# A change to a kernel

A Trainium2 kernel in raw Bass. Each change is traced through the code before it is run; then its result is given, and at the end why.

## The inputs

From the reference program:

~~~python
D_MODEL = 2048
BATCH = 1
SEQ = 256
DEPTH = 1
DEC_BATCH = 8
DEC_SEQ = 1
PAST_LEN = 256
PAGE_SIZE = 128
N_META = 16
SB_HEADS = 16
SB_HEAD_DIM = 64
D_ATTN = SB_HEADS * SB_HEAD_DIM
SB_SCALE = SB_HEAD_DIM ** -0.5
SB_BIAS_INIT = -7.0
Q_BLOCK = 128
D_CONV = D_MODEL // 2
CONV_WIDTH = 31
PEER_HEADS = 8
PEER_N_KEYS = 128
PEER_N_EXPERTS = PEER_N_KEYS * PEER_N_KEYS
PEER_QUERY_DIM = 256
PEER_HALF = PEER_QUERY_DIM // 2
PEER_TOPK = 16
PEER_TOKEN_CHUNK = 128
IN_COLS = 3 * D_ATTN + 2 * D_CONV + 2 * D_MODEL
SPLITS = (D_ATTN, 2 * D_ATTN, 3 * D_ATTN, 3 * D_ATTN + 2 * D_CONV, 3 * D_ATTN + 2 * D_CONV + D_MODEL)
RMS_EPS = 1e-6
LN_EPS = 1e-5
kernel_name = "hybrid_stickbreak_conformer_peer_step"
_drawn_inputs = setup_inputs
def setup_inputs(seed: int = 0) -> dict:
    key = jax.random.key(seed)
    ks = jax.random.split(key, 24)
    n_pages = PAST_LEN // PAGE_SIZE
    n_used = DEC_BATCH * n_pages
    n_pool = n_used + (n_used + 3) // 4
    f32 = jnp.float32
    def nrm(k, shape, scale):
        return jax.random.normal(k, shape, f32) * scale
    page_table = jax.random.permutation(ks[0], n_pool)[:n_used].reshape(DEC_BATCH, n_pages).astype(jnp.int32)
    return {
        'x_prompt': nrm(ks[1], (BATCH, SEQ, D_MODEL), 1.0),
        'x_sample': nrm(ks[2], (DEC_BATCH, DEC_SEQ, D_MODEL), 1.0),
        'cache_k': nrm(ks[3], (DEPTH, n_pool, PAGE_SIZE, SB_HEADS, SB_HEAD_DIM), 1.0),
        'cache_v': nrm(ks[4], (DEPTH, n_pool, PAGE_SIZE, SB_HEADS, SB_HEAD_DIM), 1.0),
        'state_conv': nrm(ks[5], (DEPTH, DEC_BATCH, CONV_WIDTH - 1, D_CONV), 0.5),
        'page_table': page_table,
        'meta_tokens': nrm(ks[6], (N_META, D_MODEL), 1.0),
        'norm_mix_g': 1.0 + nrm(ks[7], (DEPTH, D_MODEL), 0.02),
        'w_in': nrm(ks[8], (DEPTH, D_MODEL, IN_COLS), D_MODEL ** -0.5),
        'sb_bias': SB_BIAS_INIT + nrm(ks[22], (DEPTH, SB_HEADS), 0.1),
        'w_dw': nrm(ks[9], (DEPTH, CONV_WIDTH, D_CONV), CONV_WIDTH ** -0.5),
        'b_dw': nrm(ks[10], (DEPTH, D_CONV), 0.02),
        'conv_ln_g': 1.0 + nrm(ks[11], (DEPTH, D_CONV), 0.02),
        'conv_ln_b': nrm(ks[12], (DEPTH, D_CONV), 0.02),
        'w_branch_attn': nrm(ks[13], (DEPTH, D_ATTN, D_MODEL), D_ATTN ** -0.5),
        'w_branch_conv': nrm(ks[14], (DEPTH, D_CONV, D_MODEL), D_CONV ** -0.5),
        'w_out': nrm(ks[15], (DEPTH, D_MODEL, D_MODEL), D_MODEL ** -0.5),
        'norm_ffn_g': 1.0 + nrm(ks[16], (DEPTH, D_MODEL), 0.02),
        'w_query': nrm(ks[17], (DEPTH, D_MODEL, PEER_HEADS * PEER_QUERY_DIM), D_MODEL ** -0.5),
        'sub_keys': nrm(ks[18], (DEPTH, 2, PEER_N_KEYS, PEER_HALF), PEER_HALF ** -0.5),
        'expert_u': nrm(ks[19], (DEPTH, PEER_N_EXPERTS, D_MODEL), D_MODEL ** -0.5),
        'expert_v': nrm(ks[20], (DEPTH, PEER_N_EXPERTS, D_MODEL), 0.5 * PEER_HEADS ** -0.5),
        'norm_final_g': 1.0 + nrm(ks[21], (D_MODEL,), 0.02),
    }
def setup_inputs(seed=0):
    import zlib
    import numpy as np
    out = dict(_drawn_inputs(seed))
    spreads = {}
    factors = {'cache_k': 3.058,
     'cache_v': 2.873,
     'sb_bias': 8.0,
     'b_dw': 3.749,
     'conv_ln_g': 4.952,
     'conv_ln_b': 5.439,
     'w_branch_attn': 2.854,
     'norm_ffn_g': 4.301,
     'norm_final_g': 2.759}
    for name, (base, spread) in spreads.items():
        noise = np.random.default_rng([zlib.crc32(name.encode()), seed]).standard_normal(out[name].shape)
        drawn = base * np.exp(spread * noise) if base else spread * noise
        out[name] = __import__('jax').numpy.asarray(drawn.astype(out[name].dtype))
    for name, factor in factors.items():
        out[name] = (out[name] * factor).astype(out[name].dtype)
    return out
~~~

## The kernel

This version passes the check below. Parts that the changes do not touch are left out, as marked.

~~~python
from contextlib import ExitStack
import concourse.bass as bass
from concourse import mybir
F32 = mybir.dt.float32
F32R = mybir.dt.float32r
U32 = mybir.dt.uint32
I32 = mybir.dt.int32
ACT = mybir.ActivationFunctionType
ALU = mybir.AluOpType
AX_X = mybir.AxisListType.X
P = 128
D = 2048
# ... lines 13 to 24 left out
NK = 128
RMS_EPS, LN_EPS = 1e-6, 1e-5
HALF = 8
QT = HALF // 2
RAW, SPLIT = 4, 4
AHEAD = 3
# ... lines 31 to 35 left out
PAIR_QRY = PAIR_OUT + T_QRY // 2
PAIR_U = PAIR_QRY + NK // 2
HEAD_SPLITS = 28
DEC_PAIRS = 3
SPARE_TILE = 80
GROUPS = (32, 16)
TG = sum(GROUPS)
TD = LIVE - TG
# ... lines 44 to 54 left out
def program(nc, ctx, weights, xT, gains, u_tiles, expert_v, v_rows, cache_k, cache_v, stateT, page_table, sb_bias,
          w_dwT, conv_vecs, sub_keysT, yT, kvT, conv_p, conv_s):
    at = {}
    base = 16512
    def place(name, offset, shape, dt=F32):
        size = 4
        for n in shape[1:]:
            size *= n
        t = nc.alloc_sbuf_tensor_at(name, shape, dt, offset=base + offset)
# ... lines 64 to 72 stand in the diff
    bias = place("bias", at["gain"], [P, HEADS])
    eps = place("eps", at["bias"], [P, 2])
    pages = place("pages", at["eps"], [P, DEC * PAGES], I32)
    page_f = place("page_f", at["pages"], [P, DEC * PAGES])
    part = place("part", at["page_f"], [P, 2])
# ... lines 78 to 95 left out
    assert at["poff"] <= early
    X = 38400
    assert early <= X
# ... lines 99 to 124 left out
    assert at["sd"] <= X + 11 * 1056 and at["qb1"] <= X + 16 * 1056
    ring = place("ring", X + 16 * 1056, [P, 4, DA])
    assert at["ring"] <= Y
# ... lines 128 to 133 left out
    assert at["vb"] <= at["x"]
# ... lines 135 to 148 left out
    zeros = place("zeros", at["tri16_r"], [P, TD])
    assert at["zeros"] <= 212800
    sp_lo = place("sp_lo", at["qkv"], [P, ZW + ZM], F32R)
    assert at["sp_lo"] <= Z
    epad = place("epad", at["stn"], [P, DEC * PAGES, 32])
    vm = [place("vm0", at["epad"], [P, DA]), place("vm1", at["z"], [P, DA])]
    assert at["vm0"] <= at["sp_hi"] and at["vm1"] <= at["e"]
# ... lines 156 to 162 left out
    acc2 = place("acc2", at["work2"], [P, LIVE])
    rstd2 = place("rstd2", at["acc2"], [P, LIVE])
    root2 = place("root2", at["rstd2"], [P, LIVE])
    tmp2 = place("tmp2", at["root2"], [P, LIVE])
# ... lines 167 to 173 stand in the diff
    Wf = scratch[:]
    spare = SPARE_TILE * LIVE
    offs = [spare]
    def carve(n):
# ... lines 178 to 180 left out
    sc_all = carve(RT * 2 * PH * NK).rearrange("p (t q n) -> p t q n", t=RT, q=2 * PH)
    sh = carve(RT * 2 * NK).rearrange("p (t q n) -> p t q n", t=RT, q=2)
    shd = carve(2 * NK).rearrange("p (t q n) -> p t q n", t=1, q=2)
# ... lines 184 to 194 left out
    assert Y + 4 * offs[0] <= W2
    gsel = carve(4 * PH * PK).rearrange("p (q t k) -> p q t k", q=2, t=2)
    SPARE_PAIR = spare // TD // 2
    assert offs[0] <= NK * LIVE
    qry = Wf[:, 26 * LIVE:28 * LIVE].rearrange("p (q n) -> p q n", q=2)
    skT = Wf[:, 28 * LIVE:28 * LIVE + 2 * NK].rearrange("p (q n) -> p q n", q=2)
    chosen = place("chosen", at["scratch"], [P, 3, TT, PH, PK])
    gidx = place("gidx", at["chosen"], [P, 3, TG], I32)
    assert at["gidx"] <= 212800
    x2 = place("x2", X, [P, KD, LIVE])
    whl = [place(f"whl{s}", (at["scratch"], at["W"])[s], [P, 2, 2, TD], F32R) for s in range(2)]
    assert at["whl0"] <= at["chosen"] and 3 * (at["whl1"] - at["W"]) <= at["wld"] - at["W"]
    fin = place("fin", at["x2"], [P, 4, LIVE])
    fin_r = place("fin_r", at["fin"], [P, 4, LIVE])
    half_sum = place("half_sum", at["x2"], [P, HALF, LIVE])
    assert at["half_sum"] <= at["fin_r"]
# ... lines 211 to 216 stand in the diff
    w_dram = nc.dram_tensor("w_spill", [NK, P, TD], F32, kind="Internal").ap()
    w_cells = w_dram.rearrange("n p (t o) -> (n p t) o", o=1)
    g_dram = nc.dram_tensor("g_spill", [TG, 3, PH * PK], F32, kind="Internal").ap()
    q_dram = nc.dram_tensor("q_spill", [DEC, DA], F32, kind="Internal").ap()
    x2_dram = nc.dram_tensor("x2_spill", [P, KD, LIVE], F32, kind="Internal").ap()
    def sem(name):
        return ctx.enter_context(nc.semaphore(name))
    raw_in = [[sem(f"raw_in{s}_{r}") for r in range(2)] for s in range(RAW)]
    hi_done, lo_done, mm_done = sem("hi_done"), sem("lo_done"), sem("mm_done")
# ... lines 226 to 235 left out
    def load_half(sp, c, s, src):
        for r in range(2):
            sp.wait_ge(hi_done, 2 * c + r + 1)
            sp.wait_ge(lo_done, 2 * c + r + 1)
            sp.dma_start(raw[:, s, QT * r:QT * r + QT].rearrange("p a b -> p (a b)"),
                         src[:, QT * P * r:QT * P * (r + 1)]).then_inc(raw_in[s][r], 16)
    def raw_quarter(k):
        return raw[:, k // 2 % RAW, QT * (k % 2):QT * (k % 2) + QT]
    def split_hi(act, q0, k):
        act.wait_ge(raw_in[k // 2 % RAW][k % 2], 2 * q0 + 16 * (k // (2 * RAW)) + 16)
        act.wait_ge(mm_done, q0 + k + 1)
        nc.scalar.copy(hi[k % SPLIT][:], raw_quarter(k)).then_inc(hi_done, 1)
    def split_lo(dve, q0, k):
        dve.wait_ge(hi_done, q0 + k + 2 * RAW + 1)
        dve.wait_ge(mm_done, q0 + k + 1)
        nc.vector.tensor_tensor(lo[k % SPLIT][:], raw_quarter(k), hi[k % SPLIT][:].bitcast(F32),
                                ALU.subtract).then_inc(lo_done, 1)
    def tile_done(eng, i, b):
        eng.wait_ge(mm_done, 8 * i + 4 * b + 4 + SPLIT)
    def quarter_products(pe, q0, k, out, rhs, first, n, start, stop):
        pe.wait_ge(hi_done, q0 + k + 2 * RAW + 1)
        for j in range(QT):
            a = hi[k % SPLIT][:, j]
            pe.matmul(out, a, rhs[0][:, first + j, 0:n], start=start and j == 0, stop=False)
            pe.matmul(out, a, rhs[1][:, first + j, 0:n], start=False, stop=False)
        pe.wait_ge(lo_done, q0 + k + 2 * RAW + 1)
        for j in range(QT):
            m = pe.matmul(out, lo[k % SPLIT][:, j], rhs[0][:, first + j, 0:n], start=False,
                          stop=stop and j == QT - 1)
        m.then_inc(mm_done, 1)
    def pe_tile(pe, i, b, rhs, n, bank=None):
        for r in range(4):
            quarter_products(pe, 8 * i, 4 * b + r, ps[:, b if bank is None else bank, 0:n], rhs, QT * r, n,
                             r == 0, r == 3)
    def pe_pairs(pe, first, last, rhs, n):
        with pe.Fori(first, last) as i:
# ... lines 272 to 274 left out
    def four(split, eng, i, b):
        for k in range(4 * b + AHEAD, 4 * b + AHEAD + 4):
            split(eng, 8 * i, k)
    def act_pairs(act, first, last, even, odd):
        with act.Fori(first, last) as i:
            for b, read in ((0, even), (1, odd)):
                four(split_hi, act, i, b)
# ... lines 282 to 301 left out
    def dve_rstd(dve, n, rt, rs, tp, nth, dim, e, at_bank=7):
        dve.wait_ge(root_ready, nth)
        vchain(nc.vector.reciprocal(rs[:, 0:n], rt[:, 0:n]))
        vchain(nc.vector.tensor_scalar(tp[:, 0:n], ps[:, at_bank, 0:n], 1.0 / dim, eps[:, e:e + 1], ALU.mult, ALU.add))
        vwait(dve)
        vchain(nc.vector.scalar_tensor_tensor(out=rt[:, 0:n], in0=rs[:, 0:n], scalar=-0.5, in1=rs[:, 0:n],
                                              op0=ALU.mult, op1=ALU.mult))
        vwait(dve)
        vchain(nc.vector.tensor_tensor(rt[:, 0:n], rt[:, 0:n], tp[:, 0:n], ALU.mult))
        vwait(dve)
        vchain(nc.vector.scalar_tensor_tensor(out=rs[:, 0:n], in0=rt[:, 0:n], scalar=1.5, in1=rs[:, 0:n],
                                              op0=ALU.add, op1=ALU.mult))
        vwait(dve)
    def norm_scaled(src, slots, s, j, g, rs, n):
        nc.vector.scalar_tensor_tensor(out=slots[:, s, 0:n], in0=src[:, j, 0:n],
                                       scalar=gain[:, g, j:j + 1] if isinstance(j, int) else gain[:, g, bass.ds(j, 1)],
                                       in1=rs[:, 0:n], op0=ALU.mult, op1=ALU.mult).then_inc(norm_ready, 1)
    def norm_hi_part(act, parts, slots, s, j, count, n):
        act.wait_ge(norm_ready, count + 1)
        nc.scalar.copy(parts[0][:, j, 0:n], slots[:, s, 0:n]).then_inc(norm_hi, 1)
    def norm_lo_part(dve, parts, slots, s, j, count, n):
        dve.wait_ge(norm_hi, count + 1)
        nc.vector.tensor_tensor(parts[1][:, j, 0:n], slots[:, s, 0:n], parts[0][:, j, 0:n].bitcast(F32),
                                ALU.subtract).then_inc(norm_lo, 1)
    def pe_tile_follow(pe, i, b, rhs, n, ready, count):
        for r in range(4):
            pe.wait_ge(ready, count + QT * (r + 1))
# ... lines 329 to 401 left out
    with nc.Block() as block:
        @block.sync
        def _(sp):
            def first_quarter(n):
                s, r = n // 2, n % 2
                sp.dma_start(raw[:, s, QT * r:QT * r + QT].rearrange("p a b -> p (a b)"),
                             a_halves[s][:, QT * P * r:QT * P * (r + 1)]).then_inc(raw_in[s][r], 16)
            sp.dma_start(gain[:], gains).then_inc(gain_in, 16)
            for c in range(4):
                sp.dma_start(x[:, QT * c:QT * c + QT], xT[:, QT * c:QT * c + QT]).then_inc(x_in[c], 16)
# ... lines 412 to 434 left out
        def _(pool):
# ... lines 436 to 441 left out
            nc.gpsimd.memset(ident[:], 0.0).then_inc(const_ready, 1)
# ... lines 443 to 464 left out
            def page(n):
                cache = cache_k if n < NP else cache_v
                nc.gpsimd.indirect_dma_start(
                    ring[:, n % 4, :], None, cache,
                    bass.IndirectOffsetOnAxis(ap=rows[:, n % NP:n % NP + 1], axis=0)).then_inc(page_in[n % 4], 16)
# ... lines 470 to 520 left out
        def _(act):
            act.sem_inc(hi_done, 2 * RAW)
# ... lines 523 to 534 left out
            def copy_out(b):
                def f(i):
                    nc.scalar.copy(qkv[:, 2 * i + b, :], ps[:, b, 0:NT]).then_inc(tile_free[b], 1)
# ... lines 538 to 541 left out
            def gate_out(i, b):
                nc.scalar.copy(gates[:, 2 * (i - PAIR_GLU) + b, :], ps[:, b, 0:LIVE]).then_inc(tile_free[b], 1)
# ... lines 544 to 618 left out
            for g in range(NG):
# ... lines 620 to 640 left out
                nc.scalar.copy(sp_hi[:], e[:]).then_inc(sp_parts, 1)
# ... lines 642 to 650 left out
                if g == NG - 1:
# ... lines 652 to 656 left out
                    nc.scalar.copy(at_p[0][:, 0:KA // 2], attn[:, 0:KA // 2]).then_inc(at_hi, 1)
# ... lines 658 to 660 left out
                if g == NG - 1:
                    act.wait_ge(o_done, NG + 1)
                    nc.scalar.copy(at_p[0][:, KA // 2:KA], attn[:, KA // 2:KA]).then_inc(at_hi, 1)
                out(t + 7)
        @block.tensor
        def _(pe):
            pe.sem_inc(o_done, 1)
            pe.sem_inc(mm_done, SPLIT)
# ... lines 669 to 725 left out
            def suffix_sums(g):
                parts = sp_hi, sp_lo
                pe.wait_ge(sp_parts, 2 * (g + 1))
                for b in range(2):
                    o = ps[:, 2 + b, :]
                    last = o.rearrange("p (i c) -> p i c", i=2)[:, :, P:256]
# ... lines 732 to 813 left out
        def _(dve):
            dve.sem_inc(lo_done, 2 * RAW)
            dve.sem_inc(glu_done, 1)
            dve.wait_ge(gain_in, 16)
            for c in range(4):
                dve.wait_ge(x_in[c], 16)
                for j in range(QT * c, QT * c + QT):
                    dve.wait_ge(raw_h_hi, j + 1)
                    nc.vector.scalar_tensor_tensor(out=h2[1][:, j, :], in0=x[:, j, 0:LIVE], scalar=gain[:, 0, j:j + 1],
                                                   in1=h2[0][:, j, :].bitcast(F32), op0=ALU.mult,
                                                   op1=ALU.subtract).then_inc(raw_h_lo, 1)
# ... lines 825 to 832 left out
            def add_squares(into, more, squares, sums):
# ... lines 834 to 836 left out
                nc.vector.tensor_tensor(sqs[:, into:into + QT, :], sqs[:, into:into + QT, :],
                                        sqs[:, more:more + QT, :], ALU.add).then_inc(x_sum, 1)
            for k in range(4):
                split_lo(dve, 0, AHEAD + k)
                j = KD - 4 + k
                nc.vector.tensor_tensor(sqs[:, j, :], x[:, j, :], x[:, j, :], ALU.mult).then_inc(x_sq_dve, 1)
# ... lines 843 to 898 left out
            def page_heads(S):
                dve.wait_ge(page_used, NP + 8 * S + 8)
                nc.vector.tensor_tensor(vm[S][:].rearrange("p (h d) -> p h d", h=HEADS),
                                        ps[:, 2 + 2 * S:4 + 2 * S, :].rearrange("p a (h d) -> p (a h) d", d=HD),
                                        spread(mk16[:], 2, HD), ALU.mult).then_inc(vm_ready, 1)
# ... lines 904 to 916 left out
            def first_tap(c):
                nc.vector.tensor_scalar(yc[:, c, 0:SEQ], cv[:, c, META:META + SEQ], dw[:, c, 0:1],
                                        cvec[:, 0, c:c + 1], ALU.mult, ALU.add).then_inc(tap_done, 1)
# ... lines 920 to 1014 left out
            def softplus_lo(g):
                dve.wait_ge(sp_parts, 2 * g + 1)
                nc.vector.tensor_tensor(sp_lo[:], e[:], sp_hi[:].bitcast(F32), ALU.subtract).then_inc(sp_parts, 1)
# ... lines 1018 to 1032 left out
            for t in range(GATE_TILES):
# ... lines 1034 to 1044 left out
                elif t - 1 in Z_AFTER or t - 1 in O_AFTER:
# ... lines 1046 to 1063 left out
                    if t == GATE_TILES - 1:
                        dve.wait_ge(at_hi, 2)
                        nc.vector.tensor_tensor(at_p[1][:, KA // 2:KA], attn[:, KA // 2:KA],
                                                at_p[0][:, KA // 2:KA].bitcast(F32), ALU.subtract).then_inc(at_lo, 1)
# ... lines 1068 to 1089 left out
                if t == GATE_TILES - 3:
                    dve.wait_ge(at_hi, 1)
                    nc.vector.tensor_tensor(at_p[1][:, 0:KA // 2], attn[:, 0:KA // 2],
                                            at_p[0][:, 0:KA // 2].bitcast(F32), ALU.subtract).then_inc(at_lo, 1)
# ... lines 1094 to 1138 left out
    def mid_scalar(act):
# ... lines 1140 to 1143 left out
        for m in range(32):
# ... lines 1145 to 1162 left out
            if m in (23, 25):
                js = slice(KC // 2 * ((m - 23) // 2), KC // 2 * ((m - 23) // 2 + 1))
                act.wait_ge(silu_done, KC)
                nc.scalar.copy(cv_p[0][:, js], yc[:, js]).then_inc(cv_hi, 1)
        with act.Fori(PAIR_CV, PAIR_BR) as i:
            for b in range(2):
# ... lines 1169 to 1171 left out
                nc.scalar.copy(mx[0][:, bass.ds(2 * n, 2), :], gates[:, bass.ds(2 * n, 2), :]).then_inc(mx_hi, 1)
# ... lines 1173 to 1236 left out
        def query_tile(i, b, at=2):
# ... lines 1238 to 1257 left out
    def mid_vector(dve):
        for m in range(32):
# ... lines 1260 to 1263 left out
            if 4 <= m < 8:
                for j in (2 * (m - 4), 2 * (m - 4) + 1):
                    nc.vector.scalar_tensor_tensor(out=yc[:, j, :], in0=ps[:, 6, 0:LIVE], scalar=-1.0 / DC,
                                                   in1=yc[:, j, :], op0=ALU.mult, op1=ALU.add)\
# ... lines 1268 to 1270 left out
            if 14 <= m < 18:
                for j in (2 * (m - 14), 2 * (m - 14) + 1):
                    nc.vector.tensor_tensor(yc[:, j, :], yc[:, j, :], rstd2[:], ALU.mult).then_inc(nrm_done, 1)
            if m in (24, 26):
                js = slice(KC // 2 * ((m - 24) // 2), KC // 2 * ((m - 24) // 2 + 1))
                dve.wait_ge(cv_hi, (m - 24) // 2 + 1)
                nc.vector.tensor_tensor(cv_p[1][:, js], yc[:, js], cv_p[0][:, js].bitcast(F32),
                                        ALU.subtract).then_inc(cv_lo, 1)
            if m % 4 == 3:
# ... lines 1280 to 1282 left out
                nc.vector.tensor_tensor(gates[:, 2 * n:2 * n + 2, :], gates[:, 2 * n:2 * n + 2, :],
                                        ps[:, 2 * b:2 * b + 2, 0:LIVE], ALU.mult).then_inc(tile_free[b], 1)
# ... lines 1285 to 1287 left out
        with dve.Fori(PAIR_CV, PAIR_BR) as i:
            for b in range(2):
                four(split_lo, dve, i, b)
                n = 2 * (i - PAIR_CV) + b
                tile_done(dve, i, b)
                nc.vector.tensor_tensor(t2[:], gates[:, bass.ds(2 * n + KD, 2), :], ps[:, 2 * b:2 * b + 2, 0:LIVE],
                                        ALU.mult).then_inc(t1_done, 1)
                dve.wait_ge(t1_done, n + 1)
                nc.vector.tensor_tensor(gates[:, bass.ds(2 * n, 2), :], gates[:, bass.ds(2 * n, 2), :], t2[:],
# ... lines 1297 to 1299 left out
                nc.vector.tensor_tensor(mx[1][:, bass.ds(2 * n, 2), :], gates[:, bass.ds(2 * n, 2), :],
                                        mx[0][:, bass.ds(2 * n, 2), :].bitcast(F32), ALU.subtract)\
                    .then_inc(mx_lo, 2)
        dve.wait_ge(x_back, 16)
        with dve.Fori(PAIR_BR, PAIR_OUT) as i:
            for b in range(2):
                four(split_lo, dve, i, b)
# ... lines 1307 to 1314 left out
                nc.vector.scalar_tensor_tensor(out=raw2[1][:, t, :], in0=x[:, t, 0:LIVE],
                                               scalar=gain[:, 1, bass.ds(t, 1)],
                                               in1=raw2[0][:, t, :].bitcast(F32), op0=ALU.mult,
                                               op1=ALU.subtract).then_inc(raw2_lo, 1)
        dve.sem_inc(sc_done, 2)
        def query_out(i, b):
            tile_done(dve, i, b)
            head = i - PAIR_OUT if isinstance(i, int) else bass.ds(i - PAIR_OUT, 1)
            nc.vector.tensor_tensor(qdec[:, b, head, :], ps[:, b, SEQ:LIVE],
                                    rstd2[:, SEQ:LIVE] if isinstance(i, int) else rstd2[:, SEQ:LIVE].unsqueeze(1),
                                    ALU.mult).then_inc(dec_query, 1)
            nc.vector.tensor_tensor(qry[:, b, 0:SEQ], ps[:, b, 0:SEQ], rstd2[:, 0:SEQ], ALU.mult)\
# ... lines 1327 to 1332 left out
        four(split_lo, dve, PAIR_OUT, 0)
        split_lo(dve, 8 * PAIR_OUT, 4 + AHEAD)
        dve_rstd(dve, LIVE, root2, rstd2, tmp2, 3, D, 0)
        query_out(PAIR_OUT, 0)
        for k in range(1, 4):
            split_lo(dve, 8 * PAIR_OUT, 4 + AHEAD + k)
# ... lines 1339 to 1344 left out
        with dve.Fori(PAIR_OUT + 1, PAIR_QRY) as i:
            for b in range(2):
# ... lines 1347 to 1351 left out
                for k in range(4):
                    split_lo(dve, 8 * i, 4 * b + AHEAD + k)
                    if k == 1:
                        norm_lo_part(dve, h2, work2, b, j, CALL_N + j, LIVE)
                keep_scores(j - 1, 1 - b)
                query_out(i, b)
# ... lines 1358 to 1364 stand in the diff
    sel_made, sel_out, sel_in, idx_made = sem("sel_made"), sem("sel_out"), sem("sel_in"), sem("idx_made")
    sel_seen = sem("sel_seen")
    gat_in, gat_used = [sem(f"gat_in{b}") for b in range(3)], sem("gat_used")
    gu_in = [sem(f"gu_in{g}") for g in range(len(GROUPS))]
# ... lines 1369 to 1372 left out
    PAIR_H = PAIR_QRY + DEC_PAIRS
# ... lines 1374 to 1379 left out
    CHUNKS = NK // 4
    PAIR_W = PAIR_U - 10
    UP_CHUNKS = 3 * (PAIR_U - 1 - PAIR_W) + 1
    DROWS = PH * DEC
    rows_zero = sem("rows_zero")
    SEL = 16 * (2 + 2 * PH)
# ... lines 1386 to 1391 stand in the diff
    def group_of(j):
        return max(g for g in range(len(GROUPS)) if j >= G_FIRST[g])
    def row_slot(n):
        return n % 2 if n < TG else (n - TG) % 3
    assert HEAD_SPLITS % 4 == 0 and PAIR_S[-1] == PAIR_R and PAIR_R + 5 - PAIR_QRY <= SPARE_PAIR
    def bank(j):
        return (j + 2) % 8
    def gather_rows(n):
        j = n if n < TG else 2 * ((n - TG) // 3) + (n - TG) % 3 if (n - TG) % 3 < 2 else GROUPS[0] + (n - TG) // 3
# ... lines 1401 to 1412 stand in the diff
            if p == 0:
                with eng.Fori(0, FIRST) as i:
                    for k in range(8):
                        half(0, i, k)
                between(0, None, None)
                with eng.Fori(FIRST, LATE) as i:
                    for k in range(8):
                        half(0, i, k)
            else:
                for k in range(8):
                    half(1, 0, k)
                with eng.Fori(1, LATE) as i:
                    for k in range(8):
# ... lines 1426 to 1435 stand in the diff
        return bass.ds(n % NK if isinstance(i, int) else n, 2)
    def experts_sync(sp):
        def spill(i, b):
# ... lines 1439 to 1445 stand in the diff
                    load_half(sp, 4 * i + s, s, u_tiles[4 * (i - PAIR_QRY) + s])
                    if s == 1:
                        spill(i - 2, 1)
                    if s == 3:
                        spill(i - 1, 0)
        for s in range(RAW):
# ... lines 1452 to 1464 left out
        for g, n in enumerate(GROUPS):
# ... lines 1466 to 1471 left out
        with sp.Fori(PAIR_W, PAIR_U - 1) as i:
            for s in range(RAW):
# ... lines 1474 to 1478 left out
                if s:
                    sp.wait_ge(w_mul, 3 * (i - PAIR_W) + s)
                    cells_in(3 * (i - PAIR_W) + s - 1, s - 1)
        for s in range(RAW):
            load_half(sp, 4 * (PAIR_U - 1) + s, s, u_tiles[4 * (PAIR_U - 1 - PAIR_QRY) + s])
            if s == 1:
                spill(PAIR_U - 3, 1)
                sp.wait_ge(w_mul, UP_CHUNKS)
                cells_in(UP_CHUNKS - 1, 0)
            if s == 3:
                spill(PAIR_U - 2, 0)
        for s in range(RAW):
            load_half(sp, C0 + s, s, expert_v[0, s])
            if s == 1:
# ... lines 1493 to 1500 stand in the diff
                    load_half(sp, C0 + 4 * i + s, s, expert_v[0, 4 * i + s])
        load_half(sp, C0 + RAW, 0, expert_v[0, RAW])
        spill(PAIR_U - 1, 1)
# ... lines 1504 to 1510 stand in the diff
        for first, last in ((1, CHUNKS - UP_CHUNKS - 1), (CHUNKS - UP_CHUNKS - 1, NK // 8 - 1)):
            with sp.Fori(first, last) as i:
                for h in range(2):
                    for s in range(RAW):
# ... lines 1515 to 1521 stand in the diff
            for s in range(RAW):
                load_half(sp, C0 + NK + 4 * i + s, s, expert_v[1, 4 * i + s])
        for q in range(4):
            sp.wait_ge(y_done, q + 1)
            sp.dma_start(yT[:, 4 * q:4 * q + 4], x2[:, 4 * q:4 * q + 4, :]).then_inc(out_done, 16)
        sp.wait_ge(out_done, 64)
    def experts_gpsimd(pool):
        pool.wait_ge(w_zeroed, 16 * NK // ZERO_N)
        nc.gpsimd.memset(chosen[:, :, 2], 0.0).then_inc(rows_zero, 1)
        nc.gpsimd.memset(gacc[:], 0.0).then_inc(gacc_zero, 1)
        pool.sem_inc(gat_used, 1)
        for b in range(2):
            pool.sem_inc(u_out[b], 1)
        def add_cells(hd, t, k):
            n = P if t == 0 else TD - P
            nc.gpsimd.indirect_dma_start(w_cells, bass.IndirectOffsetOnAxis(ap=widx[0:n, t, hd, k:k + 1], axis=0),
# ... lines 1538 to 1548 left out
        for b in range(2):
            pool.wait_ge(u_out[b], 16 * NK // 2 + 1)
        pool.wait_ge(idx_made, 3)
        def gather_u(j):
            nc.gpsimd.indirect_dma_start(gu[:, j:j + 1], None, u_rows,
                                         bass.IndirectOffsetOnAxis(ap=gidx[:, 0, j:j + 1], axis=0))\
                .then_inc(gu_in[group_of(j)], 16)
        for j in range(GROUPS[0]):
            gather_u(j)
        pool.wait_ge(mm_done, 2 * C0 + SPLIT)
        for n in range(TG):
# ... lines 1560 to 1562 left out
            if 4 <= n < 4 + GROUPS[1] // 2:
                for j in range(2):
                    gather_u(GROUPS[0] + 2 * (n - 4) + j)
        for n in range(TG, 2 * TG):
# ... lines 1567 to 1569 left out
            if n == TG + 2:
                pool.wait_ge(mm_done, 2 * C0 + 2 * NK + SPLIT)
                nc.gpsimd.memset(gacc[:], 0.0).then_inc(gacc_zero, 1)
    def experts_scalar(act):
        def gelu(i, b):
            n = 2 * (i - PAIR_QRY) + b
            nc.scalar.activation(W[:, bass.ds(n, 1), :], ps[:, b:b + 1, 0:TD], ACT.Gelu_apprx_tanh)
            act.wait_ge(u_out[b], 16 * (i - PAIR_QRY) + 1)
            act.sem_inc(act_go, 1)
            nc.scalar.activation(ust[b][:], ps[:, b, TD:LIVE], ACT.Gelu_apprx_tanh).then_inc(tile_free[b], 1)
        def w_part(c, p, i, k):
            if p == 0:
# ... lines 1582 to 1587 stand in the diff
            nc.scalar.activation(w, w, ACT.Exp).then_inc(soft_act, 1)
        def up_pair(i, after):
            for k in range(8):
                split_hi(act, 8 * i, AHEAD + k)
                after(k)
# ... lines 1593 to 1595 left out
        def up_pairs(first, last):
            act_pairs(act, first, last, lambda i: gelu(i, 0), lambda i: gelu(i, 1))
# ... lines 1598 to 1606 left out
        up_pair(PAIR_U - 1, lambda k: w_part(0, 0, 0, 0) if k == 7 else None)
        def after_pass(p):
            if p == 0:
                for n, m in enumerate((1, 0, 3, 2)):
                    act.wait_ge(mm_done, 2 * C0 + 2 * NK + SPLIT - 1 + n // 2)
                    if n % 2:
                        act.wait_ge(acc_hi, m + 1)
                    nc.scalar.copy(half_sum[:, 2 * m:2 * m + 2, :],
                                   ps[:, bank(2 * m):bank(2 * m) + 2, TD:TD + LIVE]).then_inc(acc_lo, 1)
        def scaled(j):
            nc.scalar.activation(x2[:, j, :], x2[:, j, :], ACT.Copy, scale=gain[:, 2, j:j + 1]).then_inc(fin_gain, 1)
        def between(p, i, k):
            if p == 1 and isinstance(i, int) and i == LATE:
                act.wait_ge(acc_done, k // 2 + 1)
                nc.scalar.square(half_sum[:, k, :], x2[:, k, :]).then_inc(fin_sq, 1)
# ... lines 1622 to 1628 stand in the diff
            act.wait_ge(acc_done, 4 + m + 1)
            nc.scalar.square(half_sum[:, 2 * m:2 * m + 2, :], x2[:, HALF + 2 * m:HALF + 2 * m + 2, :]).then_inc(fin_sq, 1)
        act_root(act, fin_r[:, 0], 4, D, 0, LIVE, bank(0))
        act.wait_ge(fin_sq, HALF + 4)
        for j in range(HALF, KD):
            scaled(j)
    def experts_vector(dve):
        seen = {"split": 0, "steps": 0}
# ... lines 1637 to 1640 left out
        def lo_next(q0, n=1):
            for _ in range(n):
                split_lo(dve, q0, AHEAD + seen["split"])
                seen["split"] += 1
                if (q0, seen["split"]) in hooks:
                    hooks[q0, seen["split"]]()
        def top16(rows, tiles, scores, out, q0, base):
# ... lines 1648 to 1650 left out
            def best8(dst, idx, src):
                lo_next(q0)
                step(nc.vector.max(dst, src))
                lo_next(q0)
# ... lines 1655 to 1665 left out
            lo_next(q0)
# ... lines 1667 to 1672 left out
            for t in range(tiles):
                part_, v, ix = cand[rows, t].rearrange("p a b -> p (a b)"), top2[rows, t], pos2[rows, t]
                lo_next(q0)
# ... lines 1676 to 1680 left out
                lo_next(q0)
# ... lines 1682 to 1684 left out
            lo_next(q0)
# ... lines 1686 to 1694 left out
            for q in range(2):
                lo_next(q0)
# ... lines 1697 to 1699 left out
                lo_next(q0)
                after()
                step(nc.vector.tensor_tensor(m, m, spread(idx1f[rows, ts, q, :], 2, PK), ALU.mult))
                lo_next(q0)
# ... lines 1704 to 1709 left out
        def soft_first(b):
# ... lines 1711 to 1713 left out
            nc.vector.tensor_tensor(w, w, spread(top, 3, PK), ALU.subtract).then_inc(soft, 1)
        def soft_second(b):
# ... lines 1716 to 1721 left out
            nc.vector.tensor_tensor(w, w, spread(back, 3, PK), ALU.mult).then_inc(soft, 1)
        def cells_of(b):
# ... lines 1724 to 1729 left out
            nc.vector.tensor_scalar(wsum[:], second, float(P), None, ALU.mult).then_inc(cell_step, 1)
# ... lines 1731 to 1733 left out
            for t in range(RT):
                nc.vector.tensor_scalar(widx[:, t, heads], wsum[:, t], float(TD),
                                        part[:, 0:1] if t == 0 else poff[:, 2:3], ALU.mult,
# ... lines 1737 to 1742 left out
        q0 = 8 * PAIR_QRY
        seen["split"] = 1
        lo_next(q0, 2)
        dve.wait_ge(dec_scored, 1)
        dve.wait_ge(rows_zero, 1)
        step(nc.vector.tensor_copy(shd[0:DROWS, 0], ps[0:DROWS, 4, 0:2 * NK].rearrange("p (q n) -> p q n", q=2)))
        dve.wait_ge(route, seen["steps"])
        dve.sem_inc(route_seen, 1)
        top16(slice(0, DROWS), 1, shd, lambda q: chosen[0:DROWS, q, 2:3, 0:1, :], q0, 0)
        assert seen["split"] <= 8 * DEC_PAIRS
        lo_next(q0, 8 * DEC_PAIRS - seen["split"])
        DEC_STEPS = seen["steps"]
        seen["steps"] = 0
        for hd in range(PH):
            if hd % 2 == 0:
                q0 = 8 * PAIR_H + HEAD_SPLITS * hd
                seen["split"] = 0
# ... lines 1760 to 1765 left out
            top16(slice(0, P), RT, sh, lambda q: chosen[:, q, 0:RT, hd:hd + 1, :], q0, base)
            lo_next(q0, HEAD_SPLITS * (hd % 2 + 1) - seen["split"])
        def sel_from_choices():
            nc.vector.tensor_scalar(poff[:, 0:1], part[:, 0:1], float(TG - DEC - P), None, ALU.add).then_inc(sel_made, 1)
            nc.vector.tensor_tensor(mod8.rearrange("p (h t) -> p h t", t=DEC),
                                    ident[:].rearrange("p (h t) -> p h t", t=DEC),
                                    spread(iota[:, 0:DEC], 1, P // DEC), ALU.mult).then_inc(sel_seen, 1)
# ... lines 1773 to 1778 left out
            nc.vector.scalar_tensor_tensor(out=gsel[:, 1], in0=first, scalar=float(NK), in1=second,
                                           op0=ALU.mult, op1=ALU.add).then_inc(sel_made, 1)
            nc.vector.scalar_tensor_tensor(out=gsel[:, 0], in0=second, scalar=float(P), in1=first,
                                           op0=ALU.mult, op1=ALU.add).then_inc(sel_seen, 1)
            dve.wait_ge(sel_seen, 3)
            dve.wait_ge(sel_made, 2)
            for t in range(2):
                nc.vector.tensor_scalar(gsel[:, 0, t], gsel[:, 0, t], float(TG), poff[:, t:t + 1],
                                        ALU.mult, ALU.add).then_inc(sel_made, 1)
            for g, n in enumerate(GROUPS):
                nc.vector.tensor_reduce(same[:, G_FIRST[g]:G_FIRST[g] + n], ident[:].rearrange("p (r t) -> p t r", t=n),
                                        AX_X, ALU.add)
        def idx_from_sel():
            dve.wait_ge(sel_in, 16 * sum(P // n for n in GROUPS))
            nc.vector.tensor_copy(gidx[:, 0], gch[:, 0]).then_inc(idx_made, 1)
            for p in range(2):
                nc.vector.tensor_scalar(gidx[:, 1 + p], gch[:, 1], 2.0, float(p), ALU.mult,
                                        ALU.add).then_inc(idx_made, 1)
# ... lines 1797 to 1803 stand in the diff
            parts = whl[k // 2 % 2]
            nc.vector.tensor_tensor(parts[:, :, 1], W[:, chunk(i, k), :], parts[:, :, 0].bitcast(F32),
                                    ALU.subtract).then_inc(wlo_done, 2)
        def add_rows(g, n, j, b, nth):
            dve.wait_ge(gat_in[b], 16 * nth + 16)
            dve.wait_ge(gat_used, n + 1)
            nc.vector.scalar_tensor_tensor(out=gacc[:, g], in0=gat[b][:], scalar=gw[:, bass.ds(j, 1)],
                                           in1=gacc[:, g], op0=ALU.mult, op1=ALU.add).then_inc(gat_used, 1)
        def weigh_rows(g):
            rows_of = slice(G_FIRST[g], G_FIRST[g] + GROUPS[g])
            dve.wait_ge(gu_in[g], 16 * GROUPS[g])
            nc.vector.tensor_tensor(gw[:, rows_of], gu[:, rows_of], gch[:, 2, rows_of], ALU.mult).then_inc(gw_made, 1)
            dve.wait_ge(gw_made, g + 1)
        loaded = [False]
        def between(p, i, k):
            if i is None:
                weigh_rows(0)
                dve.wait_ge(gacc_zero, 1)
                loaded[0] = True
                return
            static = isinstance(i, int)
# ... lines 1825 to 1831 stand in the diff
                if k in LATE_ADDS[i - LATE]:
                    j = 4 * (i - FIRST) + LATE_ADDS[i - LATE].index(k)
                    add_rows(group_of(j), j, j, j % 2, j // 2)
            elif p == 0 and loaded[0] and k % 2 == 0:
                j = 4 * (i - FIRST) + k // 2
# ... lines 1837 to 1843 left out
            adds = (0, 2, 4) if static and i == NK // 8 - 1 else (2, 4, 6)
            if p == 1 and k in adds:
# ... lines 1846 to 1848 left out
                add_rows(m // 2, TG + 3 * i + m, 2 * i + m if m < 2 else GROUPS[0] + i, m,
                         i + (TG // 2 if m < 2 else 0))
            if p == 1 and static and i == LATE + 1 and k % 4 == 0:
                dve.wait_ge(fin_sq, HALF)
# ... lines 1853 to 1855 left out
        def after_pass(p):
            if p == 0:
                dve.wait_ge(x2_in, 16 * KD)
            def hi_part(m):
                a = HALF * p + 2 * m
                nc.vector.tensor_tensor(x2[:, a:a + 2, 0:TD], x2[:, a:a + 2, 0:TD], ps[:, bank(2 * m):bank(2 * m) + 2, 0:TD],
                                        ALU.add).then_inc(acc_hi, 1)
            def lo_part(m):
                a = HALF * p + 2 * m
                dve.wait_ge(acc_hi, a // 2 + 1)
                nc.vector.tensor_tensor(x2[:, a:a + 2, :], x2[:, a:a + 2, :],
                                        ps[:, bank(2 * m):bank(2 * m) + 2, TD:TD + LIVE], ALU.add).then_inc(acc_done, 1)
            for m in (0, 2):
                dve.wait_ge(mm_done, 2 * C0 + 2 * NK * (p + 1) + SPLIT - (1 + p) * (1 - m // 2))
# ... lines 1870 to 1877 left out
        for k in range(8):
            split_lo(dve, 8 * PAIR_R, AHEAD + k)
# ... lines 1880 to 1887 left out
        def lo_pairs(first, last):
            with dve.Fori(first, last) as i:
                for k in range(8):
                    split_lo(dve, 8 * i, AHEAD + k)
# ... lines 1892 to 1894 left out
        dve.sem_inc(w_mul, 3)
        def weighed(i, h):
            if h == 0:
                for b in range(2):
                    dve.wait_ge(tile_free[b], i + 1)
            times_up(3 * (i - PAIR_W) + h, h, i - PAIR_W)
        with dve.Fori(PAIR_W, PAIR_U - 1) as i:
            for k in range(8):
# ... lines 1903 to 1914 stand in the diff
            nc.vector.tensor_tensor(x2[:, 4 * q:4 * q + 4, :], x2[:, 4 * q:4 * q + 4, :],
                                    spread(fin_r[:, 1], 1, 4), ALU.mult).then_inc(y_done, 1)
    def experts_tensor(pe):
        pe.wait_ge(tile_free[1], PAIR_QRY + 1)
        pe_tile(pe, PAIR_QRY, 1, h2, LIVE)
        pe_pairs(pe, PAIR_QRY + 1, PAIR_U, h2, LIVE)
# ... lines 1921 to 1927 stand in the diff
                    pe.wait_ge(acc_lo, 2 * r + 2)
                if isinstance(c, int) and c == 0 and r == 1 and j >= 2:
                    pe.wait_ge(tile_free[j - 2], PAIR_U + 1)
                pe.matmul(ps[:, bank(QT * r + j), 0:2 * TD], a[:, j], whl[k // 2 % 2][:, k % 2].rearrange("p a n -> p (a n)"),
                          start=start, stop=False, skip_group_check=True)
            pe.wait_ge(lo_done, 2 * C0 + 2 * c + r + 2 * RAW + 1)
            for j in range(QT):
                m = pe.matmul(ps[:, bank(QT * r + j), 0:TD], b[:, j], whl[k // 2 % 2][:, k % 2, 0], start=False, stop=stop,
                              skip_group_check=True)
            m.then_inc(mm_done, 1)
        for p in range(2):
            for k in range(4):
                for r in range(2):
                    f(NK * p + k, k, r, k == 0, False, p == 1 and k == 0)
            with pe.Fori(1, NK // 4 - 1) as i:
                for k in range(4):
                    for r in range(2):
                        f(NK * p + 4 * i + k, k, r, False, False)
# ... lines 1946 to 1948 left out
            for n, (k, r) in enumerate(ends):
                if n == (6 if p == 0 else 4):
                    pe.wait_ge(gat_used, TG * (p + 1) + 1)
                    for j in range(HALF):
                        for g, n_g in enumerate(GROUPS):
                            t = G_FIRST[g]
                            pe.matmul(ps[:, bank(j), 2 * TD + t:2 * TD + t + n_g], gacc[:, g, P * j:P * j + P],
                                      same[:, t:t + n_g], start=False, stop=True, skip_group_check=True)
                f(NK * p + NK - 4 + k, k, r, False, k == 3)
# ... lines 1958 to 1960 left out
        for j in range(HALF):
            pe.wait_ge(fin_sq, HALF + j // 2 + 1)
            m = pe.matmul(ps[:, bank(0), 0:LIVE], ones[:], half_sum[:, j, :], start=False, stop=j == HALF - 1)
# ... lines 1964 to 1985 left out
def build(nc, arrays):
# ... lines 1987 to 1990 left out
    args["expert_v"] = args["expert_v"].rearrange("(a n) (h d) -> h n a d", a=NK, h=2)
# ... lines 1992 to 1998 left out
def kernel(**inputs):
# ... lines 2000 to 2002 left out
    def tiles(w):
        k, c = w.shape
        return w.reshape(k // (HALF * P), HALF, P, c // P, P).transpose(3, 0, 2, 1, 4)
# ... lines 2006 to 2010 left out
    w_in = tiles(a["w_in"][0])
# ... lines 2012 to 2017 left out
    weights = np.concatenate([w_in[order], w_br, tiles(a["w_out"][0]), tiles(a["w_query"][0])], axis=0)
    u = a["expert_u"][0].reshape(NK, NK, 2, HALF, P).transpose(1, 2, 4, 3, 0)
    arrays = {
        "weights": weights.reshape(-1, P, HALF * P),
# ... lines 2022 to 2045 left out
~~~

## The check

Each version is built for the chip and then run in the instruction-level simulator with its race detector on. The run must end, and the outputs must be finite and agree with the reference within bounds. A version can fail by a data race, a semaphore race, a deadlock, NaN or inf, wrong values, a read of memory that it has not written, or a refusal by the build. The simulator fills memory that was never written with NaN and refuses most reads of bytes that still belong to an earlier tile. The race detector takes semaphore waits and drains, with what follows from them, as order. Queue order serves between TensorE's matmuls and transposes, except in the row-tile case below; on another engine it does not order a compute instruction's write after an earlier compute instruction's read, whatever the distance. It also counts as data races, when nothing orders them, two engines on one PSUM bank and 32-partition quadrant, reads included; two matmuls from different row tiles of one tiling mode into one bank and quadrant; and two Pool instructions in which different Q7 cores both read or both write the same 16 partitions, the cores being counted from each operand's start partition. A wait on an engine's compute instruction covers its earlier compute instructions. Most reads of SBUF or PSUM bytes last written under another tensor's name are refused, padding included.

## Change 1, to the kernel above

~~~diff
--- before.py
+++ after.py
@@ -64,9 +64,11 @@
         at[name] = -(-(offset + size) // 32) * 32
         return t
     raw = place("raw", 0, [P, RAW, HALF, P])
-    hi = [place(f"hi{s}", at["raw"] + 2048 * s, [P, QT, P], F32R) for s in range(SPLIT)]
-    lo = [place(f"lo{s}", at["hi3"] + 2048 * s, [P, QT, P], F32R) for s in range(SPLIT)]
-    ident = place("ident", at["lo3"], [P, P])
+    hi_all = place("hi", at["raw"], [P, SPLIT * QT, P], F32R)
+    lo_all = place("lo", at["hi"], [P, SPLIT * QT, P], F32R)
+    hi = [hi_all[:, QT * s:QT * s + QT] for s in range(SPLIT)]
+    lo = [lo_all[:, QT * s:QT * s + QT] for s in range(SPLIT)]
+    ident = place("ident", at["lo"], [P, P])
     ones = place("ones", at["ident"], [P, P])
     iota = place("iota", at["ones"], [P, P])
     gain = place("gain", at["iota"], [P, 3, KD])
@@ -167,7 +169,9 @@
     raw2 = [place("raw2_hi", QK, [P, KD, LIVE], F32R), place("raw2_lo", QK + 16896, [P, KD, LIVE], F32R)]
     W = place("W", Y, [P, NK, TD])
     wld = place("wld", at["W"], [P, 3, 4, TD])
-    gacc = place("gacc", at["wld"], [P, len(GROUPS), HALF * P])
+    more = at["W"] + 16 * TD
+    assert more + 8192 >= at["wld"]
+    gacc = place("gacc", more + 8192, [P, len(GROUPS), HALF * P])
     gat2 = place("gat2", at["gacc"], [P, HALF * P])
     scratch = place("scratch", Y, [P, NK * LIVE])
     assert at["gat2"] <= at["scratch"]
@@ -211,6 +215,12 @@
     gat = [place(f"gat{b}", at["fin_r"] + 4096 * b, [P, HALF * P]) for b in range(2)]
     assert at["gat1"] <= Y
     gat.append(gat2)
+    wlast = place("wlast", at["gacc"], [P, 4, TD])
+    assert at["wlast"] <= at["gat2"]
+    hi_more = place("hi_more", more, [P, SPLIT * QT, P], F32R)
+    hi8 = hi + [hi_more[:, QT * s:QT * s + QT] for s in range(SPLIT)]
+    hi_pair = [(hi_all if s < 2 else hi_more)[:, HALF * (s % 2):HALF * (s % 2) + HALF] for s in range(4)]
+    lo_pair = [lo_all[:, HALF * s:HALF * s + HALF] for s in range(2)]
     ps = ctx.enter_context(nc.psum_tensor("ps", [P, 8, 512], F32))
     u_dram = nc.dram_tensor("u_spill", [NK, P, TG], F32, kind="Internal").ap()
     u_rows = u_dram.rearrange("n p (t o) -> (n p t) o", o=1)
@@ -1358,7 +1368,7 @@
         split_lo(dve, 8 * PAIR_QRY, AHEAD)
         keep_scores(2 * (PAIR_QRY - PAIR_OUT) - 1, 1)
     route, route_seen = sem("route"), sem("route_seen")
-    u_out, w_in, w_mul = [sem("u_out0"), sem("u_out1")], [sem(f"w_in{h}") for h in range(3)], sem("w_mul")
+    u_out, w_in, w_mul = [sem("u_out0"), sem("u_out1")], [sem(f"w_in{h}") for h in range(4)], sem("w_mul")
     soft, soft_act, widx_made = sem("soft"), sem("soft_act"), sem("widx_made")
     w_added = [sem("w_added0"), sem("w_added1")]
     cell_step, poff_made = sem("cell_step"), sem("poff_made")
@@ -1386,6 +1396,7 @@
     C0 = 4 * PAIR_U
     LATE = NK // 8 - 4
     FIRST = 4
+    FAR = 5
     LATE_ADDS = [(0, 2, 4, 6), (0, 2, 4, 6), (0, 2, 4, 6), (0, 2, 3, 4)]
     assert CHUNKS - UP_CHUNKS == FIRST and 4 * (LATE - FIRST + 4) == TG and 3 * (NK // 8) == TG and GROUPS == (32, 16)
     G_FIRST = [sum(GROUPS[:g]) for g in range(len(GROUPS))]
@@ -1401,12 +1412,11 @@
         index = gidx[:, 1 + n // TG, j:j + 1]
         nc.gpsimd.indirect_dma_start(gat[row_slot(n)][:], None, v_rows,
                                      bass.IndirectOffsetOnAxis(ap=index, axis=0)).then_inc(gat_in[row_slot(n)], 16)
-    def halves(eng, w_part, split, between, after_pass):
-        def half(p, i, k, last=2):
+    def halves(eng, split, w_part, between, after_pass):
+        def half(p, i, k):
             c = NK * p + 8 * i + k
-            for r in range(last):
-                split(eng, C0 * 2 + 2 * (c - k), 2 * k + AHEAD + r)
-            if k % 2 == 0 and last == 2:
+            split(c, k)
+            if k % 2 == 0 and not (isinstance(c, int) and c + 2 >= 2 * NK):
                 w_part(c + 2, p, i, k + 2)
             between(p, i, k)
         for p in range(2):
@@ -1426,10 +1436,7 @@
                         half(1, i, k)
             for i in range(LATE, NK // 8):
                 for k in range(8):
-                    if p == 0 or i < NK // 8 - 1 or k < 6:
-                        half(p, i, k)
-                    elif k == 6:
-                        half(p, i, k, 1)
+                    half(p, i, k)
             after_pass(p)
     def chunk(i, k):
         n = 8 * i + k
@@ -1439,7 +1446,7 @@
             sp.wait_ge(tile_free[b], i + 2)
             sp.dma_start(u_dram[2 * (i - PAIR_QRY) + b], ust[b][:]).then_inc(u_out[b], 16)
         def cells_in(m, h):
-            sp.dma_start(wld[:, h], w_dram[bass.ds(4 * m, 4)].rearrange("n p t -> p n t")).then_inc(w_in[h], 16)
+            sp.dma_start(wld[:, h] if h < 3 else wlast[:], w_dram[bass.ds(4 * m, 4)].rearrange("n p t -> p n t")).then_inc(w_in[h], 16)
         def u_tiles_in(first, last):
             with sp.Fori(first, last) as i:
                 for s in range(RAW):
@@ -1493,8 +1500,7 @@
                 spill(PAIR_U - 2, 1)
             if s == 3:
                 spill(PAIR_U - 1, 0)
-        sp.wait_ge(w_mul, UP_CHUNKS + 1)
-        cells_in(UP_CHUNKS, 1)
+        cells_in(UP_CHUNKS, 3)
         def stream(first, last):
             with sp.Fori(first, last) as i:
                 for s in range(RAW):
@@ -1504,7 +1510,7 @@
         for s in range(1, RAW):
             load_half(sp, C0 + RAW + s, s, expert_v[0, RAW + s])
         sp.wait_ge(w_mul, UP_CHUNKS + 4)
-        cells_in(UP_CHUNKS + 1, 1)
+        cells_in(UP_CHUNKS + 1, 3)
         stream(2, 3)
         sp.dma_start(x2[:, 0], x2_dram[:, 0]).then_inc(x2_in, 16)
         sp.dma_start(x2[:, KD - 1], x2_dram[:, KD - 1]).then_inc(x2_in, 16)
@@ -1515,7 +1521,7 @@
                         load_half(sp, C0 + 8 * i + 4 * h + 4 + s, s, expert_v[0, 8 * i + 4 * h + 4 + s])
                         if first == 1 and h == 1 and s == 0:
                             sp.wait_ge(w_mul, UP_CHUNKS + i + 4)
-                            cells_in(UP_CHUNKS + i + 1, 1)
+                            cells_in(UP_CHUNKS + i + 1, 3)
                 sp.dma_start(x2[:, bass.ds(i, 1)], x2_dram[:, bass.ds(i, 1)]).then_inc(x2_in, 16)
         stream(NK // 4 - 1, NK // 4)
         with sp.Fori(0, NK // 4) as i:
@@ -1582,6 +1588,10 @@
                 act.wait_ge(w_mul, CHUNKS + 3 if isinstance(i, int) and i else UP_CHUNKS + 3)
             act.wait_ge(mm_done, 2 * C0 + 2 * c)
             nc.scalar.copy(whl[k // 2 % 2][:, :, 0], W[:, chunk(i, k), :]).then_inc(whi_done, 2)
+        def split_far(q0, k):
+            act.wait_ge(raw_in[k // 2 % RAW][k % 2], 2 * q0 + 16 * (k // (2 * RAW)) + 16)
+            act.wait_ge(mm_done, q0 + k + 1 - SPLIT)
+            nc.scalar.copy(hi8[k % (2 * SPLIT)][:], raw_quarter(k)).then_inc(hi_done, 1)
         def exp_weights(b):
             act.wait_ge(soft, SOFT * b + 2)
             w = chosen[:, 2, 0:TT if b == 0 else RT, BATCH * b:BATCH * b + BATCH]
@@ -1622,7 +1632,16 @@
             if p == 1 and isinstance(i, int) and i == LATE + 1:
                 act.wait_ge(fin_sq, k + 1)
                 scaled(k)
-        halves(act, w_part, split_hi, between, after_pass)
+        def split(c, k):
+            for r in range(2):
+                if not (isinstance(c, int) and 2 * c + FAR + r >= 4 * NK):
+                    split_far(2 * C0 + 2 * (c - k), 2 * k + FAR + r)
+        for k in range(AHEAD, FAR):
+            if k < SPLIT:
+                split_hi(act, 2 * C0, k)
+            else:
+                split_far(2 * C0, k)
+        halves(act, split, w_part, between, after_pass)
         nc.scalar.activation(gw[:, 0:2], eps[:], ACT.Sqrt)
         act.wait_ge(half_total, 2)
         for m in range(4):
@@ -1797,7 +1816,7 @@
         def times_up(m, h, nth):
             dve.wait_ge(w_in[h], 16 * nth + 16)
             wv = W[:, bass.ds(4 * m, 4), :]
-            nc.vector.tensor_tensor(wv, wv, wld[:, h], ALU.mult).then_inc(w_mul, 1)
+            nc.vector.tensor_tensor(wv, wv, wld[:, h] if h < 3 else wlast[:], ALU.mult).then_inc(w_mul, 1)
         def w_part(c, p, i, k):
             dve.wait_ge(whi_done, c + 1)
             dve.wait_ge(mm_done, 2 * C0 + 2 * c)
@@ -1825,7 +1844,7 @@
             if p == 0 and not static and not loaded[0] and k == 3:
                 for b in range(2):
                     dve.wait_ge(tile_free[b], PAIR_U + 1)
-                times_up(i + UP_CHUNKS, 1, i + UP_CHUNKS // 3)
+                times_up(i + UP_CHUNKS, 3, i)
             if p == 0 and static:
                 if i == LATE and k == 0:
                     weigh_rows(1)
@@ -1903,12 +1922,20 @@
                 split_lo(dve, 8 * i, AHEAD + k)
                 if k in (1, 3, 5):
                     weighed(i, k // 2)
-        for k in range(8):
+        for k in range(7):
             split_lo(dve, 8 * (PAIR_U - 1), AHEAD + k)
             if k == 1:
                 weighed(PAIR_U - 1, 0)
         w_part(0, 0, 0, 0)
-        halves(dve, w_part, split_lo, between, after_pass)
+        def split(c, k):
+            if isinstance(c, int) and c + 1 >= 2 * NK:
+                return
+            q0, k = 2 * C0 + 2 * (c - k), k + 1
+            dve.wait_ge(hi_done, q0 + 2 * k + 2 * RAW + 2)
+            dve.wait_ge(mm_done, q0 + 2 * k + 2)
+            nc.vector.tensor_tensor(lo_pair[k % 2][:], raw[:, k % RAW], hi_pair[k % 4][:].bitcast(F32),
+                                    ALU.subtract).then_inc(lo_done, 2)
+        halves(dve, split, w_part, between, after_pass)
         dve_rstd(dve, LIVE, fin_r[:, 0], fin_r[:, 1], fin_r[:, 2], 4, D, 0, bank(0))
         for q in range(4):
             dve.wait_ge(fin_gain, HALF if q < 2 else KD if q == 3 else KD - 4)
@@ -1921,7 +1948,7 @@
         def f(c, k, r, start, stop, again=False):
             pe.wait_ge(wlo_done, c + 1)
             pe.wait_ge(hi_done, 2 * C0 + 2 * c + r + 2 * RAW + 1)
-            a, b = hi[(2 * k + r) % SPLIT], lo[(2 * k + r) % SPLIT]
+            a, b = hi8[(2 * k + r) % (2 * SPLIT)], lo[(2 * k + r) % SPLIT]
             for j in range(QT):
                 if again and j % 2 == 0:
                     pe.wait_ge(acc_hi, (QT * r + j) // 2 + 1)
~~~

### Trace

**Step 1. The hunks.**
- H1: `hi`, `lo` become slices of `hi_all`, `lo_all` ([P,16,128], 8192 B each); `ident` keeps its address.
- H2: `more = at["W"] + 16*TD`; `gacc` moves to `more + 8192`, and `gat2` still follows it.
- H3: new `wlast` on `gat2`'s bytes; `hi_more` at `more`, over `wld` slots 1 and 2; `hi8`, `hi_pair`, `lo_pair`.
- H4: fourth semaphore `w_in[3]`.
- H5: `FAR = 5`.
- H6: `halves` calls `split(c, k)`; new guard on `w_part`; tail cases removed.
- H7: `cells_in` with h=3 writes `wlast`; `sp.wait_ge(w_mul, UP_CHUNKS + 1)` removed; later chunks use h=3.
- H8: ACT `split_far`, prologue, `split`.
- H9: `times_up` reads `wlast`, count `i`.
- H10: DVE `range(7)`, paired `split`, `lo_done` += 2.
- H11: PE reads `hi8[(2k+r) % 8]`.

**Step 2. Constants.** LIVE = 256+8 = 264 (1056 B strides), TG = 48, TD = 216. CHUNKS = 32, FIRST = 4, so UP_CHUNKS = 28, consistent with 3·9+1. Let Q = 2·C0 = 8·PAIR_U. Offsets: `hi_done` and `lo_done` start at 8, `mm_done` at 4. So, for the quarters traced below, `mm_done ≥ n+5` means global quarter n is finished.

**Step 3. Space, relative to Y.** `W` ends at 128·864 = 110592. `wld` slots are 3456 B each and end at 120960. `more` = 114048; `hi_more` ends at 122240 ≥ 120960. `gacc` (8192) ends at 130432, `gat2` (4096) at 134528, `scratch` at 128·1056 = 135168: 640 B spare. `wlast` ends at 133888 ≤ 134528. `whl1` ends at 110592+3456 = 114048, exactly `more`, so no overlap. The asserts hold.

**Step 4. ACT quarter count.** `up_pair(PAIR_U-1)` does k = 3..10, that is up to Q+2. The prologue does Q+3 (`split_hi`, `hi[3]`) and Q+4 (`split_far`, `hi8[4]`). Half c does quarters 2c+5 and 2c+6. The guard `>= 4*NK` = 512 lets c=253 do only 511, and c=254, 255 none. The sequence is contiguous. q0−Q = 2(c−k) is a multiple of 16, so slot = quarter mod 8 and `raw_in` counts match `split_hi`. PE: c = 4i+k gives quarter 2c+r ≡ 2k+r mod 8, the same slot.

**Step 5. `split_far`'s `mm_done` wait.** For quarter n it needs n−3, meaning quarter n−8 is finished, the previous PE reader of that slot. For n = Q+8..Q+10 the slots 0..2 held Q..Q+2, and n = Q+11 covers Q+3. DVE also reads the old `hi`: PE finishing n−8 followed its wait on `lo_done` for n−8, so that read is covered by transitivity.

**Step 6. DVE pairs.** `range(7)` ends at k=9, quarter Q+1. `split(c)` handles half c+1, quarters 2c+2 and 2c+3: c=0 gives Q+2, Q+3; c=254 gives 510, 511; c=255 returns. For global half h (k+1 in the code), `hi_done ≥ 2h+10` means quarter 2h+1 is copied. `mm_done ≥ 2h+2` means 2h−3 is finished, the last reader of `lo_pair[h%2]` (quarters 2h−4, 2h−3). `hi_pair[h%4]`: s=0,1 give `hi_all` rows 0:8, 8:16, slots 0–3; s=2,3 give `hi_more`, slots 4–7; half h uses slots 2h, 2h+1 mod 8. At k=8, `raw[:,0]` and `hi_pair[0]` are right. `raw_in` for both quarters is covered through `hi_done`. All SBUF operands start at partition 0.

**Step 7. Semaphore race on `lo_done` += 2?** Before the first pair `lo_done` = Q+10; it jumps to Q+12. PE waits Q+2c+r+9, and SP waits 2c+r+1. An odd target is crossed by exactly one DVE instruction, in one engine's order, so no second increment can meet it. `w_in[3]`: four DMAs, waits 16, 32, 48, 64 for i=0..3.

**Step 8. `wlast` reuse.** `w_mul` starts at 3; after chunk m it is m+4. Chunk 28 ends at 32. `wait_ge(w_mul, UP_CHUNKS+4)` = 32 precedes chunk 29; loop i=1 waits 33, i=2 waits 34, loading chunks 30, 31 (loop bound CHUNKS−UP_CHUNKS−1 = 3). Each load follows the previous read, so one DMA is in flight on `w_in[3]`. `times_up` reads under the name `wlast`, written by that DMA.

**Step 9. The removed wait.** It guarded `wld[:,1]`, no longer the target. Does the first `wlast` write meet earlier users of bytes 130432..133888, which lie in `scratch`? SP already waited `w_mul ≥ 28` in an earlier loop, at `s == 1`, so DVE work before chunk 24's multiply is ordered. The carve addresses and some readers of `gsel` are in lines left out. `gch[:,2]` is read late by `weigh_rows`; its placement is not printed.

**Step 10. `hi_more` over `wld` slots 1, 2.** First write: quarter Q+4 to `hi8[4]`, bytes 114048..116096, `wld[:,1]`. The last DVE reads of `wld[:,1]`, `wld[:,2]` are chunks 25, 26 (`w_mul` 29, 30), in pair PAIR_U−2. Is ACT's write ordered after them? It waits `mm_done ≥ Q+1`, quarter Q−4 finished. PE waited `lo_done` for Q−4; DVE issued that `split_lo` in pair PAIR_U−1 (k=1: Q−8+3+1), after both multiplies, and a wait on an engine's compute instruction covers its earlier compute instructions. Also `w_part(0,0,0,0)` at k==7 stands before the prologue on ACT, with a visible wait `UP_CHUNKS + 3` = 31 in its p==0 branch. No DMA writes slots 1, 2 after chunk 26, whose completion DVE awaited. Ordered.

**Step 11. `gat2` over `wlast`.** `row_slot(n)` is 2 only for n ≥ TG, first at n = TG+2 = 50. The last `wlast` read is chunk 31 at i=3, before any `add_rows` (these begin at i = FIRST). The Pool waits before each gather are in lines left out (1560–1562, 1567–1569); any `gat_used` wait above 1 falls after that multiply on DVE. `gat[0]`, `gat[1]` do not move.

**Step 12. Moved `gacc`.** It now spans 122240..130432, disjoint from `hi_more` and `wlast`. Its memset follows `w_zeroed`; the earlier `scratch` users of the 1280 B newly covered at its top are not printed. Those bytes were formerly `gat2`'s, written much later. W tiles 80–127 and carve regions start at 80·1056 = 84480; `offs[0]` cannot be formed.

**Step 13. Deadlock?** ACT quarter n needs raw half n//2, loaded after `lo_done` for quarter n−8, and mm n−8. DVE half h needs ACT 2h+1 and mm 2h−3. For c=0: ACT prologue Q+4 needs lo of Q−4, already issued. ACT half c: quarters 2c+5, 2c+6 need lo of 2c−2, from DVE half c−1; then `w_part(c+2)` needs `mm_done ≥ Q+2c+4`, quarter 2c−1 finished, which needs lo of half c−1 and hi 2c−1. DVE at c does half c+1 (hi 2c+3, produced in ACT half c−1) before its `w_part`. At i=0, k=3, `tile_free[1]` comes from ACT's last gelu; its position relative to `halves` is in lines left out. SP: chunk 29's wait for 32 comes after halves 4..7 are loaded, and DVE's k=3 needs no half past 5. No cycle appears.

**Step 14. `w_part` guard.** Skipped when c+2 ≥ 256, that is c=254, as before; c=126 still runs with `chunk` reduced mod NK. At the pass boundary DVE c=127 splits half 128 before `after_pass(0)`, needing ACT quarter 257 (ACT c=126) and mm 253, both free of the `acc` waits.

**Step 15. Forecast.** Counts, slots and addresses agree, and no printed line leads to a fault. The riskiest new access is the first `hi_more` write over `wld[:,1]`, closed by `act.wait_ge(mm_done, q0 + k + 1 - SPLIT)` through `lo_done`. Remaining doubt lies in the early `gacc` memset and first `wlast` load against unprinted `scratch` users, where a race is possible. A pass is expected.

Verdict before the run: it passes the check (chance of passing: 62 in 100).

### Result

The version passed the check. It also gave the right result on a Trainium2 chip.

## Why change 1 passed

A near version read memory that it had not written, or went out of bounds:

~~~text
RuntimeError: Attempt to read data for sbuf tensor hi_pair1_170 (id: 127) accessed memory that's potentially conflicting with
  - hi2_52 (line 63, 
~~~

From that version to this one:

~~~diff
--- before.py
+++ after.py
@@ -65,7 +65,9 @@
         return t
     raw = place("raw", 0, [P, RAW, HALF, P])
-    hi = [place(f"hi{s}", at["raw"] + 2048 * s, [P, QT, P], F32R) for s in range(SPLIT)]
-    lo = [place(f"lo{s}", at["hi3"] + 2048 * s, [P, QT, P], F32R) for s in range(SPLIT)]
-    ident = place("ident", at["lo3"], [P, P])
+    hi_all = place("hi", at["raw"], [P, SPLIT * QT, P], F32R)
+    lo_all = place("lo", at["hi"], [P, SPLIT * QT, P], F32R)
+    hi = [hi_all[:, QT * s:QT * s + QT] for s in range(SPLIT)]
+    lo = [lo_all[:, QT * s:QT * s + QT] for s in range(SPLIT)]
+    ident = place("ident", at["lo"], [P, P])
     ones = place("ones", at["ident"], [P, P])
     iota = place("iota", at["ones"], [P, P])
@@ -216,7 +218,8 @@
     wlast = place("wlast", at["gacc"], [P, 4, TD])
     assert at["wlast"] <= at["gat2"]
-    hi8 = [hi[s] if s < SPLIT else place(f"hi{s}", more + 2048 * (s - SPLIT), [P, QT, P], F32R) for s in range(2 * SPLIT)]
-    hi_pair = [place(f"hi_pair{s}", (at["raw"] if s < 2 else more) + 4096 * (s % 2), [P, HALF, P], F32R) for s in range(4)]
-    lo_pair = [place(f"lo_pair{s}", at["hi3"] + 4096 * s, [P, HALF, P], F32R) for s in range(2)]
+    hi_more = place("hi_more", more, [P, SPLIT * QT, P], F32R)
+    hi8 = hi + [hi_more[:, QT * s:QT * s + QT] for s in range(SPLIT)]
+    hi_pair = [(hi_all if s < 2 else hi_more)[:, HALF * (s % 2):HALF * (s % 2) + HALF] for s in range(4)]
+    lo_pair = [lo_all[:, HALF * s:HALF * s + HALF] for s in range(2)]
     ps = ctx.enter_context(nc.psum_tensor("ps", [P, 8, 512], F32))
     u_dram = nc.dram_tensor("u_spill", [NK, P, TG], F32, kind="Internal").ap()
~~~

The weak place was the new paired subtraction on VectorE, which reads two quarters at once through `hi_pair[k % 4]`. ScalarE writes those quarters one at a time through `hi[k % SPLIT]` or `hi8`. The deciding rule comes from the check, not from the Trainium skill: most reads of bytes last written under another tensor's name are refused.

In the near version `hi_pair1` was its own tensor at `at["raw"] + 4096`, on the bytes of `hi2` and `hi3`. The first paired split (c = 0, `k + 1` = 1) reads `hi_pair[1]`, quarters `2 * C0 + 2` and `2 * C0 + 3`, written under those two names. The message names this pair: `hi_pair1_170` against `hi2_52`.

Here `hi = [hi_all[:, QT * s:QT * s + QT] ...]` and `hi_pair = [(hi_all if s < 2 else hi_more)[...]]` slice the same tensors, so writer and reader share a name. `lo_pair` and `lo` both slice `lo_all`. The near version's separate `lo_pair` tensors would likely have been refused at TensorE's read (not run). The original kernel had no such fault, since each quarter was written and read under one name.

Order comes from `dve.wait_ge(hi_done, q0 + 2 * k + 2 * RAW + 2)`. Both versions use the same addresses; the near version on a chip is not run.

The trace in hindsight. Step 6 decided it: it mapped `hi_pair` onto rows of `hi_all` and `hi_more` and recounted the waits. It never stated that the shared name is what makes the read legal, and step 15 named another access as the riskiest.

Step 12 is false in "W tiles 80–127 and carve regions start at 80·1056 = 84480". Only the carve starts there. `W` tile 80 starts at 80·864 = 69120, and 84480 lies in tile 97.

Steps 9, 11, 12 and 13 rested on left-out lines, and step 2 inferred LIVE = 264. The pass settles, for the checker, the doubts about the first `wlast` load, the `gacc` memset, `gat2` over `wlast` and `tile_free[1]`.

To carry over. When a change makes one instruction read or write several buffers as one wider operand, check that the wide view and the narrow views are slices of one placed tensor. A second tensor at the same address is refused by this checker at most reads of bytes last written under the other name.
